# Two-layer transformer: differential attention, state-space and Fourier mixing, modulated feed-forward

A Trainium2 kernel in Tile, and a series of changes to it. Each change is traced through the code, then its result is given.

`run` loops over two layers, and each layer runs `in_proj`, `attention`, `out_proj` and `ffn`, while generators such as `mixers`, `glu` and `mod_pe` are advanced between their steps as filler work. Most large products split fp32 values into a high and a low `F32R` part, and TensorE accumulates the partial products in PSUM. In `attention`, `scores` computes two maps per head into `C` (context keys) and `S` (sequence keys), VectorE takes the negated maxima into `mx`, and ScalarE applies `AF.Exp`; `combine` and `values` then mix the maps and multiply by `V`. Tiles come from tagged pools with a fixed number of slots, and a slot is handed on when every access to its tile is finished. The framework derives the semaphores from tile accesses and tracks PSUM accesses by bank.

## The inputs

The reference program's inputs, by name, type and shape:

~~~text
x: float32 [1, 1024, 1024]
c: float32 [1, 1024]
ctx: float32 [1, 256, 1024]
c_ctx: float32 [1024]
w_mod: float32 [2, 1024, 6144]
b_mod: float32 [2, 6144]
g_norm1: float32 [2, 1024]
w_in: float32 [2, 1024, 2048]
g_qnorm: float32 [2, 64]
g_knorm: float32 [2, 64]
lam_q1: float32 [2, 64]
lam_k1: float32 [2, 64]
lam_q2: float32 [2, 64]
lam_k2: float32 [2, 64]
g_subln: float32 [2, 128]
ssm_a_re: float32 [2, 2, 16, 64]
ssm_a_im: float32 [2, 2, 16, 64]
ssm_log_dt: float32 [2, 2, 16]
ssm_b_re: float32 [2, 2, 16, 64, 16]
ssm_b_im: float32 [2, 2, 16, 64, 16]
ssm_c_re: float32 [2, 2, 16, 16, 64]
ssm_c_im: float32 [2, 2, 16, 16, 64]
ssm_d: float32 [2, 256]
w_glu: float32 [2, 256, 256]
b_glu: float32 [2, 256]
w_fnet: float32 [2, 4, 64, 64]
w_out: float32 [2, 1024, 1024]
g_norm2: float32 [2, 1024]
w_ff1: float32 [2, 1024, 4096]
w_ff2: float32 [2, 4096, 1024]
~~~

## The kernel

This version passes the check below. Parts that the changes do not touch are left out, as marked.

~~~python
import math
from itertools import chain
from contextlib import ExitStack, contextmanager, nullcontext
import numpy as np
import concourse.bacc as bacc
import concourse.bass as bass
import concourse.tile as tile
from concourse import mybir
from concourse.bass_utils import run_bass_kernel_spmd
from concourse.masks import make_identity
F32 = mybir.dt.float32
F32R = mybir.dt.float32r
BF16 = mybir.dt.bfloat16
I32 = mybir.dt.int32
AF = mybir.ActivationFunctionType
ALU = mybir.AluOpType
AX = mybir.AxisListType
DEPTH = 2
D = 1024
SEQ = 1024
CTX = 256
TOK = SEQ + CTX
NH = 4
DH = 64
SG = 16
SN = 64
SP = 16
NCH = TOK // 8
FF = 4096
EPS = 1e-6
KD = D // 128
GROUPS = ((0, 512), (512, 512), (1024, 256))
_INS = ('x', 'c', 'ctx', 'c_ctx', 'w_mod', 'b_mod', 'g_norm1', 'w_in', 'g_qnorm', 'g_knorm',
# ... lines 34 to 58 left out
class Block:
    def __init__(self, ctx, tc, io, out):
        self.tc, self.nc, self.io, self.out = tc, tc.nc, io, out
        self.pools = {}
        self.n = 0
        self.smtag = 'sm'
        ctx.enter_context(self.scope(cst=1, psm=1, s5=16, kv=4, w4=8, r2=3, t2=4))
        self.pools['pd'] = ctx.enter_context(tc.tile_pool(name='pd', bufs=1, space=bass.MemoryType.DRAM))
    @contextmanager
    def scope(self, psum=None, **bufs):
        old = dict(self.pools)
        with ExitStack() as ctx:
            for n, b in bufs.items():
                self.pools[n] = ctx.enter_context(self.tc.tile_pool(name=self.nm(n + '_'), bufs=b, reuse_waits='tile'))
            for n, b in (psum or {}).items():
                self.pools[n] = ctx.enter_context(self.tc.tile_pool(
                    name=self.nm(n + '_'), bufs=b, space=bass.MemoryType.PSUM, reuse_waits='tile'))
            yield
        self.pools = old
    def dense(self, f, **bufs):
        return self.scope(psum={'b': 8 - f, 'f': f}, **bufs)
    def nm(self, s):
        self.n += 1
        return f'{s}{self.n}'
    def tl(self, pool, shape, dt=F32):
        return self.pools[pool].tile(list(shape), dt, tag=pool, name=self.nm(pool + '_t'))
    def s5(self, shape, dt=F32):
        return self.tl('s5', shape, dt)
    def w4(self, shape, dt=F32):
        return self.tl('w4', shape, dt)
    def r2(self, shape=(128, 512), dt=F32):
        return self.tl('r2', shape, dt)
    def t2(self, shape=(128, 512), dt=F32):
        return self.tl('t2', shape, dt)
    def bg(self, shape, dt=F32):
        return self.tl('bg', shape, dt)
    def pb(self, shape=(128, 512)):
        return self.tl('b', shape)
    def pf(self, shape=(128, 512)):
        return self.tl('f' if 'f' in self.pools else 'b', shape)
    def psmall(self, shape, tag, bufs, dt=F32):
        return self.pools['psm'].tile(list(shape), dt, tag=tag, name=self.nm(tag), bufs=bufs)
    def sm(self, cols, dt=F32):
        return self.psmall([128, 32], self.smtag, 5, dt)[:, 0:cols]
    def c1(self, shape, name, dt=F32):
        return self.pools['cst'].tile(list(shape), dt, tag=name, name=self.nm(name))
    def dram(self, shape, name):
        return self.pools['pd'].tile(list(shape), F32, tag=name, name=name)
    def rsqrt(self, x, y, n):
        self.nc.gpsimd.tensor_tensor(y, x, self.mhalf[:, 0:n], ALU.pow)
# ... lines 109 to 122 left out
    def cmul(self, eng, o, a, b, t):
        eng.tensor_tensor(t[0], a[0], b[0], ALU.mult)
        eng.tensor_tensor(t[1], a[1], b[1], ALU.mult)
        eng.tensor_tensor(t[2], a[0], b[1], ALU.mult)
        eng.tensor_tensor(t[3], a[1], b[0], ALU.mult)
        eng.tensor_tensor(o[0], t[0], t[1], ALU.subtract)
        eng.tensor_tensor(o[1], t[2], t[3], ALU.add)
    def split(self, raw, h, l, eng=None):
        self.nc.scalar.copy(h, raw)
        (eng or self.nc.vector).tensor_tensor(l, raw, h, ALU.subtract)
    def load_raw(self):
# ... lines 134 to 167 left out
        return raw, rows, bm, scr, ab
    def setup(self, rows, bm):
        nc, io = self.nc, self.io
        self.idn = self.c1([128, 128], 'idn')
# ... lines 172 to 208 left out
    def lambdas(self):
# ... lines 210 to 215 left out
        for j in range(2):
            nc.vector.tensor_tensor(pr[:, j], lam[:, 2 * j], lam[:, 2 * j + 1], ALU.mult)
        s = self.sm(4)
        nc.vector.reduce_sum(s.rearrange('p (j l) -> p j l', j=2), pr, axis=AX.X)
        e = self.sm(4)
        self.exp_exact(e, s, 4)
        self.nlam = self.c1([128, 2], 'nlam')
        nc.vector.tensor_tensor(self.nlam, e[:, 2:4], e[:, 0:2], ALU.subtract)
        self.lam0 = [0.8 - 0.6 * math.exp(-0.3 * l) for l in range(DEPTH)]
# ... lines 225 to 227 left out
    def xtiles(self):
        t = [self.tl('kv', [128, 2, TOK]) for _ in range(4)]
        return [t[k // 2][:, k % 2] for k in range(KD)]
    def load_x(self, raws):
        nc, io = self.nc, self.io
        X = self.xtiles()
        ssq = self.c1([128, 10], 'ssq0')
        rb = []
        for g, (s, w) in enumerate(GROUPS):
            nt = w // 128
            raw = raws[g * 4:g * 4 + nt]
            for t, r in enumerate(raw):
                jk = self.tl('qk', [128, D], BF16)
                nc.scalar.activation(jk, r, AF.Square, accum_out=ssq[:, g * 4 + t:g * 4 + t + 1])
            for k in range(KD):
                p = self.pb()
                for t in range(nt):
                    nc.tensor.transpose(p[:, t * 128:(t + 1) * 128], raw[t][:, k * 128:(k + 1) * 128], self.idn)
                if k % 2:
                    nc.vector.tensor_copy(X[k][:, s:s + w], p[:, :w])
                else:
                    nc.scalar.copy(X[k][:, s:s + w], p[:, :w])
        ms, rs = self.sm(10), self.sm(10)
        nc.vector.tensor_scalar(ms, ssq, 1.0 / D, EPS, ALU.mult, ALU.add)
        self.rsqrt(ms, rs, 10)
        for g, (s, w) in enumerate(GROUPS):
            rb.append(self.norm_rb(rs[:, g * 4:], w))
        return X, rb
    def mod_apply(self, l, j0, nb, pv):
        nc = self.nc
        mod = self.mod[l][:, j0:j0 + nb, :]
        bs = self.bmod[:, l, j0:j0 + nb].unsqueeze(2).to_broadcast([128, nb, 2])
        nc.vector.tensor_tensor(mod, pv[:, :, 0:2], bs, ALU.add)
        if pv.shape[2] == 4:
            nc.vector.tensor_tensor(mod, pv[:, :, 2:4], mod, ALU.add)
        for m, gn in ((1, self.gn1), (4, self.gn2)):
            lo, hi = max(j0, m * 8), min(j0 + nb, m * 8 + 8)
            if lo < hi:
                nc.vector.scalar_tensor_tensor(self.am[l][m // 4][:, lo - m * 8:hi - m * 8], self.mod[l][:, lo:hi, :], 1.0,
                                               gn[:, l, lo - m * 8:hi - m * 8].unsqueeze(2).to_broadcast([128, hi - lo, 2]),
                                               ALU.add, ALU.mult)
    def mod_first(self, l):
        nc, io = self.nc, self.io
        cs = self.c1([128, KD, 4], 'cs', F32R)
        cf = self.cf = self.c1([128, KD, 4], 'cf')
        ca = self.cact.rearrange('p v k -> p k v')
        nc.vector.memset(cf, 0.0)
        nc.vector.tensor_copy(cf[:, :, 0:2], ca)
        nc.scalar.copy(cs[:, :, 0:2], ca)
        nc.vector.tensor_tensor(cs[:, :, 2:4], ca, cs[:, :, 0:2], ALU.subtract)
        for b in range(2):
            ps = [self.pf((4, 512)) for _ in range(2)]
            for k in range(KD):
                raw = self.s5([128, 1024])
                self.fetched = nc.sync.dma_start(raw, io['w_mod'][l, k * 128:(k + 1) * 128, b * 1024:(b + 1) * 1024])
                if k % 2 == 0:
                    for j in range(2):
                        nc.tensor.matmul(ps[j], cf[:, k], raw[:, j * 512:j * 512 + 512], start=(k == 0), stop=(k == KD - 1))
                    continue
                w = [self.w4([128, 1024], F32R) for _ in range(2)]
                nc.scalar.copy(w[0], raw)
                (nc.gpsimd if k % 3 == 1 and b * KD + k < 13 else nc.vector).tensor_tensor(w[1], raw, w[0], ALU.subtract)
                for j in range(2):
                    for e in range(2):
                        nc.tensor.matmul(ps[j], cs[:, k], w[e][:, j * 512:j * 512 + 512],
                                         start=(k == 0 and e == 0), stop=(k == KD - 1 and e == 1))
            pt = self.pb((128, 8, 4))
            for j in range(2):
                o = self.tl('qk', (4, 512))
                (nc.scalar.copy, nc.vector.tensor_copy)[j](o, ps[j])
                for i in range(4):
                    nc.tensor.transpose(pt[:, j * 4 + i], o[:, i * 128:i * 128 + 128], self.idn[0:4, 0:4])
            self.mod_apply(l, b * 8, 8, pt)
    def mod_rest(self, l, blocks, wt, at, dve, n=512, gate=False):
        nc, io = self.nc, self.io
        nb = n // 128
        def reduce(b, acc):
            if gate:
                r = self.sm(8).rearrange('p (i v) -> p i v', v=2)
                for v in range(2):
                    p = self.pf((128, 4, 128))
                    for i in range(nb):
                        nc.tensor.transpose(p[:, i], acc[v][:, i * 128:i * 128 + 128], self.idn)
                    nc.vector.reduce_sum(r[:, :, v], p, axis=AX.X)
                self.mod_apply(l, b * nb, nb, r)
                return
            p = self.pf((128, nb, 2))
            for i in range(nb):
                for v in range(2):
                    nc.tensor.matmul(p[:, i, v:v + 1], acc[v][:, i * 128:i * 128 + 128], self.ones[:, 0:1],
                                     start=(i + v == 0), stop=(i + v == nb), skip_group_check=True)
            self.mod_apply(l, b * nb, nb, p)
        prev = None
        for b in blocks:
            if n < 512 and prev is not None:
                reduce(*prev)
                prev = None
            acc = [at([128, n]) for _ in range(2)]
            for k in range(KD):
                w = wt([128, n])[:, 0:n]
                with self.tc.issue_after(self.fetched.ins) if gate else nullcontext():
                    nc.sync.dma_start(w, io['w_mod'][l, k * 128:(k + 1) * 128, b * n:(b + 1) * n])
                for v in range(2):
# ... lines 331 to 336 left out
                    else:
                        pr = (w if v else wt([128, n])[:, 0:n]) if k else acc[v]
                        nc.gpsimd.tensor_tensor(pr, w, c.to_broadcast([128, n]), ALU.mult)
                        if k:
                            nc.gpsimd.tensor_tensor(acc[v], acc[v], pr, ALU.add)
                if k % 2 == 1:
                    yield
                if prev is not None and k == 3:
                    reduce(*prev)
                    prev = None
# ... lines 347 to 350 left out
    def mod_pe(self, l, blocks):
        nc, io = self.nc, self.io
        bursts = [(b, hf) for b in blocks for hf in range(2)]
        def load(i):
            b, hf = bursts[i]
            ws = []
            for q in range(4):
                w = self.tl('t2' if i % 2 else ('r2', 'r2', 'r2', 'mw')[q], [128, 512])
                nc.sync.dma_start(w, io['w_mod'][l, (hf * 4 + q) * 128:(hf * 4 + q + 1) * 128, b * 512:b * 512 + 512])
                ws.append(w)
            return ws
        nxt = load(0)
        yield
        for i, (b, hf) in enumerate(bursts):
            ws = nxt
            if i + 1 < len(bursts):
                nxt = load(i + 1)
            if hf == 0:
                o = self.bg((2, 2, 512))
            p = self.pb((2, 512))
            for q in range(4):
                nc.tensor.matmul(p, self.cf[:, hf * 4 + q, 0:2], ws[q], start=(q == 0), stop=(q == 3))
            nc.scalar.copy(o[:, hf], p)
            yield
            if hf:
                pt = self.pb((128, 4, 4))
                for j in range(4):
                    for e in range(2):
                        nc.tensor.transpose(pt[:, j, 2 * e:2 * e + 2], o[:, e, j * 128:j * 128 + 128], self.idn[0:2, 0:2])
                self.mod_apply(l, b * 4, 4, pt)
                yield
    def norm_rb(self, rs, w):
        nc = self.nc
        dg = self.t2()
        for t in range(w // 128):
            nc.vector.tensor_scalar(dg[:, t * 128:(t + 1) * 128], self.idn, rs[:, t:t + 1], None, ALU.mult)
        rb = self.pb()
        nc.tensor.matmul(rb[:, :w], self.ones, dg[:, :w], start=True, stop=True)
        return rb
    def norm_stats(self, X, s, w):
        nc = self.nc
        nt = w // 128
        acc = []
        for k in range(KD):
            q = self.tl('acc' if k == 1 else 't2', (128, 512))
# ... lines 396 to 398 left out
            else:
                a, eng = (acc[1], nc.gpsimd) if k in (3, 5) else (acc[0], nc.vector)
                eng.tensor_tensor(a[:, :w], a[:, :w], q[:, :w], ALU.add)
                if k == KD - 1:
                    nc.vector.tensor_tensor(acc[0][:, :w], acc[0][:, :w], acc[1][:, :w], ALU.add)
            yield
        ps = self.pb((128, nt))
        for t in range(nt):
            nc.tensor.matmul(ps[:, t:t + 1], acc[0][:, t * 128:(t + 1) * 128], self.ones[:, 0:1],
                             start=(t == 0), stop=(t == nt - 1), skip_group_check=True)
        ms, rs = self.sm(nt), self.sm(nt)
        nc.vector.tensor_scalar(ms, ps, 1.0 / D, EPS, ALU.mult, ALU.add)
        self.rsqrt(ms, rs, nt)
        yield
        yield self.norm_rb(rs, w)
    def norm(self, X, H, L, s, w, A, B):
        for rb in self.norm_stats(X, s, w):
            yield
        self.norm_apply(X, H, L, s, w, rb[:, :w], A, B)
        yield
    def norm_apply(self, X, H, L, s, w, rb, A, B):
        nc = self.nc
        v = 0 if s < SEQ else 1
        for k in range(KD):
            t = self.t2()
            nc.vector.scalar_tensor_tensor(t[:, :w], X[k][:, s:s + w], A[:, k, v:v + 1], rb, ALU.mult, ALU.mult)
            nc.scalar.activation(H[k][:, s:s + w], t[:, :w], AF.Identity, bias=B[:, k, v:v + 1])
            if k in (1, 4):
                nc.scalar.activation(t[:, :w], t[:, :w], AF.Identity, bias=B[:, k, v:v + 1])
                nc.gpsimd.tensor_tensor(L[k][:, s:s + w], t[:, :w], H[k][:, s:s + w], ALU.subtract)
            else:
                nc.vector.scalar_tensor_tensor(L[k][:, s:s + w], t[:, :w], B[:, k, v:v + 1], H[k][:, s:s + w],
                                               ALU.add, ALU.subtract)
    def norm1(self, X, rb):
        with self.tc.high_priority():
            self.mod_first(0)
        H, L = self.pairs()
        for s, w in ((0, 256), (256, 256), (512, 512), (1024, 256)):
            o = s % 512
            self.norm_apply(X, H, L, s, w, rb[s // 512][:, o:o + w], self.am[0][0], self.mod[0][:, 0:8, :])
        return H, L
    def pairs(self):
        t = [self.s5([128, TOK], F32R) for _ in range(2 * KD)]
        return t[0:4] + t[8:12], t[4:8] + t[12:16]
    def spill(self, X):
        for k in range(KD):
            self.nc.sync.dma_start(self.XD[k], X[k])
    def rope_tables(self, l):
# ... lines 447 to 451 left out
        for j, n in enumerate(('g_qnorm', 'g_knorm')):
            g = self.c1([128, 64], f'g{j}')
            nc.sync.dma_start(g, io[n][l:l + 1, :].to_broadcast([128, 64]))
            if j == 0:
                nc.vector.tensor_scalar(g, g, DH ** -0.5, None, ALU.mult)
            self.gq.append(g)
            gs = self.c1([128, 64], 'gs')
            nc.vector.tensor_scalar(gs[:, 0:32], g[:, 32:64], -1.0, None, ALU.mult)
            nc.vector.tensor_copy(gs[:, 32:64], g[:, 0:32])
# ... lines 461 to 464 left out
            self.rope.append(tb)
    def qk_post(self, p, j, t, dst):
        nc = self.nc
        v = nc.vector
# ... lines 469 to 471 left out
        nc.scalar.activation(sq, p, AF.Square)
        ss, rs = self.sm(8), self.sm(8)
        v.reduce_sum(ss, sq, axis=AX.X)
        v.tensor_scalar(ss, ss, 1.0 / DH, EPS, ALU.mult, ALU.add)
        self.rsqrt(ss, rs, 8)
        if t < 8:
            tc, ts = (self.rope[j][:, h, t].unsqueeze(1).to_broadcast([128, 8, 64]) for h in range(2))
            v.tensor_tensor(dst, n, tc, ALU.mult)
            halves = [x.rearrange('p h (s d) -> p h s d', s=2) for x in (sq, n, ts)]
            v.tensor_tensor(halves[0], halves[1][:, :, ::-1], halves[2], ALU.mult)
            v.tensor_tensor(dst, dst, sq, ALU.add)
        else:
            v.tensor_tensor(dst, n, self.gq[j].unsqueeze(1).to_broadcast([128, 8, 64]), ALU.mult)
        v.tensor_tensor(dst, dst, rs.unsqueeze(2).to_broadcast([128, 8, 64]), ALU.mult)
    def stack(self, dst, x):
        nc = self.nc
        p = self.pb((128, 4, 128))
        for h in range(NH):
            nc.tensor.transpose(p[:, h], x[:, 2 * h:2 * h + 2].rearrange('p m d -> p (m d)'), self.idn)
        st = [self.t2((128, 4, 128), F32R) for _ in range(2)]
        self.split(p, *st)
        for e in range(2):
            nc.sync.dma_start(dst[e], st[e].bitcast(F32))
    def in_weights(self, l, j, ks=range(KD), eng=None):
        W = []
        for k in ks:
            r = self.r2()
            self.fetched = self.nc.sync.dma_start(r, self.io['w_in'][l, k * 128:(k + 1) * 128, j * 512:(j + 1) * 512])
            w = self.w4([128, 2, 512], F32R)
            self.split(r, w[:, 0], w[:, 1], eng)
            W.append(w)
        return W
    def in_proj(self, l, H, L, V, W0, pre):
# ... lines 505 to 507 left out
        for j in (3, 1, 0):
            W = W0 if j == 3 else self.in_weights(l, j)
            for t in range(10):
                if last and t >= 8 and j == 0:
                    continue
                if j == 3 and t and pre is not None:
                    next(pre, None)
                cols = 256 if (last and t >= 8 and j == 3) else 512
                ts = slice(t * 128, (t + 1) * 128)
                p = self.pb()
                n = 0
                for k in range(KD):
# ... lines 520 to 522 left out
                if j < 2:
                    q = self.tl('qk', (128, 8, 64))
                    self.qk_post(p.rearrange('p (h d) -> p h d', h=8), j, t, q)
                    late.append(([self.KD[:, e, :, ts].rearrange('h p c -> p h c') if j else
                                  self.QD[t, e].rearrange('p (h c) -> p h c', h=NH) for e in range(2)], q))
                else:
                    f = self.t2()
                    nc.scalar.copy(f[:, :cols], p[:, :cols])
                    if t < 8:
                        nc.sync.dma_start(self.UF[0:SEQ].rearrange('(p i) c -> i p c', i=8)[7 - t], f)
                    else:
                        for i4 in range(4):
                            r = SEQ + (15 - t - (t - 8) * 3 - i4) * 32
                            nc.sync.dma_start(self.UF[r:r + 32, 0:cols], f[i4 * 32:i4 * 32 + 32, :cols])
                if len(late) > 2:
                    self.stack(*late.pop(0))
                yield
        W = self.in_weights(l, 2)
        for half in range(2):
            for t in range(10):
                ts = slice(t * 128, (t + 1) * 128)
                p = self.pb()
                n = 0
                for k in range(4 * half, 4 * half + 4):
# ... lines 547 to 550 left out
                    if t % 5 == 0:
                        V.append(self.tl('kv', [128, 5, 512]))
                    nc.scalar.copy(V[t // 5][:, t % 5], p)
                else:
                    v = V[t // 5][:, t % 5]
                    nc.vector.tensor_tensor(v, v, p, ALU.add)
                if t % 2 and late:
                    self.stack(*late.pop(0))
                if t % 2:
                    yield
    def attention(self, l, V):
        nc = self.nc
        ST = []
        def load_k(h):
            ST.append([self.s5([128, TOK], F32R) for _ in range(2)])
            for m in range(2):
                for e in range(2):
                    nc.sync.dma_start(ST[h][m][e * 64:e * 64 + 64].bitcast(F32), self.KD[h, e, m * 64:m * 64 + 64])
        def load_q(t, pool='qs'):
            QS = [self.tl(pool, [128, 2, 4, 128], F32R) for _ in range(2)]
            for e in range(2):
                src = self.QD[t, e].rearrange('(m d) c -> d m c', m=2)
                for r in range(2):
                    dst = QS[e][r * 64:r * 64 + 64].rearrange('p m h c -> p m (h c)')
                    nc.sync.dma_start(dst.bitcast(F32), src)
            return QS
        def scores(h, t, QS, n):
            full = t < 8
            def product(dst, m, a, b):
                for e in range(2):
                    nc.tensor.matmul(dst, QS[e][:, m, h], ST[h][m][:, a:b], start=(e == 0), stop=(e == 1))
            C = self.pb((128, 2, CTX))
            for m in range(2):
                product(C[:, m], m, SEQ, TOK)
            mx = self.psmall([128, 2, 2], 'mx', 4)
            sm = self.psmall([128, 2, 2], 'es', 5)
            nc.vector.tensor_reduce(mx[:, :, 0], C, AX.X, ALU.max, negate=True)
            PR = [E[m][n % 4] for m in range(2)]
            for m in range(2):
                if full:
                    S = self.tl('s', [128, SEQ])
                    for a in (0, 512):
                        product(S[:, a:a + 512], m, a, a + 512)
                    nc.vector.tensor_reduce(mx[:, m, 1:2], S, AX.X, ALU.max, negate=True)
                    nc.vector.tensor_tensor(mx[:, m, 0:1], mx[:, m, 0:1], mx[:, m, 1:2], ALU.min)
                    nc.scalar.activation(PR[m][:, 0:SEQ], S, AF.Exp, bias=mx[:, m, 0:1], accum_out=sm[:, m, 1:2])
                nc.scalar.activation(PR[m][:, SEQ:TOK], C[:, m], AF.Exp, bias=mx[:, m, 0:1], accum_out=sm[:, m, 0:1])
            if full:
                nc.vector.tensor_tensor(sm[:, :, 0], sm[:, :, 0], sm[:, :, 1], ALU.add)
            return PR, sm
        def combine(h, t, PR, sm):
            k0 = 0 if t < 8 else SEQ
            r = self.psmall([128, 2], 'rr', 4)
            nc.vector.reciprocal(r, sm[:, :, 0])
            nc.vector.scalar_tensor_tensor(r[:, 1:2], sm[:, 0, 0:1], r[:, 1:2], self.nlam[:, l:l + 1], ALU.mult, ALU.mult)
            k1 = TOK - (512 if l else 0)
            nc.vector.scalar_tensor_tensor(PR[0][:, k0:k1], PR[1][:, k0:k1], r[:, 1:2], PR[0][:, k0:k1], ALU.mult, ALU.add)
            if k1 < TOK:
                nc.gpsimd.tensor_scalar(PR[1][:, k1:], PR[1][:, k1:], r[:, 1:2], None, ALU.mult)
                nc.gpsimd.tensor_tensor(PR[0][:, k1:], PR[0][:, k1:], PR[1][:, k1:], ALU.add)
            return PR[0], r[:, 0:1]
        def values(h, t, PR, r0, AX4, ssq, n):
            WT = WTS[n % 2]
            full = t < 8
            po = self.pb((128, 384))
            o = po[:, 256:384]
            for s, w in ((SEQ, CTX), (0, 512), (512, 512))[:3 if full else 1]:
                p = po[:, 0:256] if s == SEQ else self.pb()
                for c in range(0, w, 128):
                    nc.tensor.transpose(p[:, c:c + 128], PR[:, s + c:s + c + 128], self.idn)
                nc.scalar.copy(WT[:, s:s + w], p[:, :w])
            ks = (8, 9, 0, 1, 2, 3, 4, 5, 6, 7)[:10 if full else 2]
            for c, kt in enumerate(ks):
                nc.tensor.matmul(o, WT[:, kt * 128:(kt + 1) * 128], V[kt // 5][:, kt % 5, h * 128:(h + 1) * 128],
                                 start=(c == 0), stop=(c == len(ks) - 1))
            nc.vector.tensor_scalar(AX4[:, h], o, r0, None, ALU.mult)
            jk = self.tl('jk', [128, 128])
            nc.scalar.activation(jk, AX4[:, h], AF.Square, accum_out=ssq[:, h:h + 1])
            if h == NH - 1:
                ms, rs = self.sm(4), self.sm(4)
                nc.vector.tensor_scalar(ms, ssq, 1.0 / 128, EPS, ALU.mult, ALU.add)
                self.rsqrt(ms, rs, 4)
                nc.gpsimd.tensor_tensor(AX4, AX4, rs.unsqueeze(2).to_broadcast([128, NH, 128]), ALU.mult)
        def finish(t, AX4, pool='ot'):
            p = self.pb((128, 4, 128))
            for a in range(NH):
                nc.tensor.transpose(p[:, a], AX4[:, a], self.idn)
            OT = self.tl(pool, [128, 4, 128])
            nc.scalar.activation(OT, p, AF.Copy, scale=self.gsub[:, l:l + 1])
            nc.sync.dma_start(self.MD[0:NH, :, t * 128:(t + 1) * 128].rearrange('h p c -> p h c'), OT)
        pend, done = [], []
        load_k(0)
        order = range(8) if l == DEPTH - 1 else (0, 1, 2, 8, 3, 4, 9, 5, 6, 7)
        nxt = load_q(0, 'w4')
        for h in range(1, NH):
            load_k(h)
        E = [[self.s5([128, TOK]) for _ in range(4)] for _ in range(2)]
        ww = self.tl('kv', [128, 2, TOK])
        WTS = [ww[:, i] for i in range(2)]
        for i, t in enumerate(order):
            QS = nxt
            if i + 1 < len(order):
                nxt = load_q(order[i + 1])
            AX4 = self.tl('ax' if i + 1 < len(order) else 't2', [128, 4, 128])
            ssq = self.psmall([128, 4], 'ssq', 3)
            for h in range(NH):
# ... lines 657 to 671 left out
    def ssm_setup(self, scr, raw):
        nc, io = self.nc, self.io
        v = nc.vector
        N = 32
# ... lines 676 to 706 left out
        PW = self.bg([128, 9, 2, N])
# ... lines 708 to 735 left out
        for l in range(2):
            ls = slice(l * 16, l * 16 + 16)
            PT = self.bg([128, 2, 8, 2, SG])
# ... lines 739 to 742 left out
        WT = self.tl('pt', [128, 26, 2, N])
# ... lines 744 to 753 left out
        for l in range(2):
            for b in (0, 4):
                WS = self.tl('pu', [128, 4, 52, 2])
                nc.scalar.copy(WS, WT[:, :, :, l * 16 + b * 2:l * 16 + b * 2 + 8].rearrange('p k j (b g) -> p b (k j) g', g=2))
                nc.sync.dma_start(self.WD[l][b:b + 4].rearrange('b p k j g -> p b (k j g)'), WS.rearrange('p b k g -> p b (k g)'))
    def ssm_weights(self, l, dma):
# ... lines 760 to 774 left out
        BB = self.bg([128, 2, SG, SP])
# ... lines 776 to 778 left out
        CC = self.bg([128, 2, SG, SP])
# ... lines 780 to 787 left out
    def ssm_params(self, l, eng, eng2):
        nc = self.nc
        PT = self.tl('pt', [128, 2, 8, 2, SG])
        nc.sync.dma_start(PT, self.TD[l])
        lo, hi = slice(0, 64), slice(64, 128)
        for b in range(8):
# ... lines 794 to 796 left out
            BW = self.tl('bw', [128, 264])
            BC = BW[:, 0:160].rearrange('p (e g q) -> p e g q', e=5, g=2)
            WT = BW[:, 160:264].rearrange('p (k j g) -> p j g k', k=26, j=2)
# ... lines 800 to 806 left out
            BV = self.bg([128, 2, 2, 128])
            R = self.bg([128, 2, 2, 128])
# ... lines 809 to 818 left out
            VT = self.tl('bh' if 'bh' in self.pools else 'bg', [128, 2, 2, 128])
# ... lines 820 to 824 left out
            KF = self.tl('bh' if 'bh' in self.pools else 'bg', [16, 2, 15 * SP])
# ... lines 826 to 843 left out
            TB = self.tl('bh' if 'bh' in self.pools else 'bg', [128, 2, 2, NCH])
# ... lines 845 to 858 left out
    def ssm(self, l):
# ... lines 860 to 863 left out
        HH = work[:, 0]
        ut = self.tl('kv', [128, 2560])
        U = ut[:, 0:2048].rearrange('c (j f) -> c j f', j=8)
# ... lines 867 to 869 left out
        def x1(i, part=128):
            return work[0:part, 1, 2 * i:2 * i + 2]
        def states(b):
            g0 = b * 2
            PA = self.tl('pa', [128, 2, 5, 128])
# ... lines 875 to 880 left out
            CS = self.bg([128, 2, 2, NCH])
# ... lines 882 to 884 left out
            UC = x1(2, 32)[:, :, 0:128]
            UM = ut[:, 2048:2304].rearrange('c (g f) -> c g f', g=2)
# ... lines 887 to 893 left out
            UT = x1(b % 2)
            nc.scalar.copy(UT, p)
            VS = self.bg([128, 2, 2, NCH])
# ... lines 897 to 916 left out
            S = VS
# ... lines 918 to 955 left out
    def glu(self, l):
        nc, io = self.nc, self.io
        last = l == DEPTH - 1
        c0 = 32 if last else 0
        hh = self.tl('kv', [128, 2, 8, NCH])
        hT = [hh[:, b] for b in range(2)]
        for b in range(2):
            nc.sync.dma_start(hT[b][:, :, c0:], self.HD[b * 8:b * 8 + 8, :, :, c0:].rearrange('g q i c -> (g q) i c'))
        wg = self.w4((128, 2, 256))
        nc.sync.dma_start(wg, io['w_glu'][l].rearrange('(k p) c -> p k c', p=128))
        for o in range(2):
            for (s, w) in GROUPS[:2 if last else 3]:
                hv = [hT[k][:, s // 128:s // 128 + 4, 32:160] if s < SEQ else hT[k][:, :, 0:32] for k in range(2)]
                sh = (128, 4, 128) if s < SEQ else (128, 8, 32)
                z = self.pb(sh)
                for k in range(2):
                    nc.tensor.matmul(z, wg[:, k, o * 128:o * 128 + 128], hv[k], start=(k == 0), stop=(k == 1))
                th = self.w4(sh)
                nc.scalar.activation(th, z, AF.Tanh, bias=self.bgl[:, l, o:o + 1])
                nc.vector.scalar_tensor_tensor(th, th, 1.0, hv[o], ALU.add, ALU.mult)
                nc.sync.dma_start(self.MD[4 + o][:, s:s + w], th.rearrange('p a b -> p (a b)'))
            yield
    def fnet(self, l):
# ... lines 979 to 991 left out
        BD = self.tl('fb', [128, 2, 256])
        nc.vector.tensor_copy(BD.rearrange('p h c -> p (h c)'), p.rearrange('p h s c -> p (h s c)'))
        MM = self.tl('kv', [128, 2, TOK])
        M = [MM[:, b] for b in range(2)]
# ... lines 996 to 1011 left out
        for hf in range(2):
            X = [self.bg([128, 512]) for _ in range(2)]
            for e in range(2):
                nc.scalar.copy(X[e], ps[hf][e])
            P, Q = self.pf((128, 2, 256)), self.pf((128, 2, 256))
# ... lines 1017 to 1033 left out
        if not last:
# ... lines 1035 to 1038 left out
            for hf in range(2):
# ... lines 1040 to 1042 left out
                X = self.bg([128, 512])
# ... lines 1044 to 1053 left out
    def out_proj(self, l, fill):
        nc, io = self.nc, self.io
        groups = GROUPS if l < DEPTH - 1 else ((0, 512), (512, 256), (768, 256))
        X = self.xtiles()
        H, L = self.pairs()
        wo = io['w_out'][l].rearrange('(k p) c -> p k c', p=128)
        def mix(g):
            s, w = groups[g]
            for k in range(KD):
                r = self.r2()
                nc.sync.dma_start(r[:, :w], self.MD[k][:, s:s + w])
                self.split(r[:, :w], H[k][:, s:s + w], L[k][:, s:s + w])
        def weights(c):
            W = [self.tl('w4' if c < 4 else 'wo', [128, KD, 128], F32R) for _ in range(2)]
            for a in range(2):
                r = self.r2((128, 4, 128))
                nc.sync.dma_start(r, wo[:, a * 4:a * 4 + 4, c * 128:(c + 1) * 128])
                self.split(r, W[0][:, a * 4:a * 4 + 4], W[1][:, a * 4:a * 4 + 4])
            return W
        W = {0: weights(0)}
# ... lines 1074 to 1100 left out
    def ffn(self, l, X, H, L, pre, fill, tail):
# ... lines 1102 to 1106 left out
        def up(f):
            W = [self.w4([128, KD, 128], F32R) for _ in range(2)]
            for a in range(2):
                r = self.r2((128, 4, 128))
                self.fetched = nc.sync.dma_start(r, w1[:, a * 4:a * 4 + 4, f * 128:(f + 1) * 128])
                self.split(r, W[0][:, a * 4:a * 4 + 4], W[1][:, a * 4:a * 4 + 4])
            return W
        def first(W, hid, g):
            s, w = GROUPS[g]
            p = self.pb()
            q = 0
            for k in range(KD):
                for a, b in ((0, H), (0, L), (1, H)):
                    nc.tensor.matmul(p[:, :w], W[a][:, k], b[k][:, s:s + w], start=(q == 0), stop=(q == 23))
                    q += 1
            t = self.t2()
            nc.scalar.activation(t[:, :w], p[:, :w], AF.Relu)
            nc.vector.tensor_tensor(t[:, :w], p[:, :w], t[:, :w], ALU.mult)
            self.split(t[:, :w], hid[0][:, s:s + w], hid[1][:, s:s + w])
        def down(f):
            W = [self.w4([128, D], F32R) for _ in range(2)]
            for a in range(2):
                r = self.r2()
                nc.sync.dma_start(r, w2[f * 128:(f + 1) * 128, a * 512:(a + 1) * 512])
                self.split(r, W[0][:, a * 512:(a + 1) * 512], W[1][:, a * 512:(a + 1) * 512])
            return W
        def second(parts, c, g):
            s, w = GROUPS[g]
            cs = slice(c * 128, (c + 1) * 128)
            p = self.pb()
            n = 3 * len(parts)
            for q in range(n):
                hid, W = parts[q // 3]
                a, b = ((0, 0), (0, 1), (1, 0))[q % 3]
                nc.tensor.matmul(p[:, :w], W[a][:, cs], hid[b][:, s:s + w], start=(q == 0), stop=(q == n - 1))
            xs = X[c][:, s:s + w]
            nc.vector.scalar_tensor_tensor(xs, p[:, :w], self.mod[l][:, 40 + c, g // 2:g // 2 + 1], xs, ALU.mult, ALU.add)
# ... lines 1144 to 1200 left out
    def store_part(self, X, o, i, a, copy):
        p = self.pb()
        for k in range(4):
            self.nc.tensor.transpose(p[:, k * 128:(k + 1) * 128], X[a * 4 + k][:, i * 128:(i + 1) * 128], self.idn)
        copy(o[:, a * 512:(a + 1) * 512], p)
    def norm_next(self, l, X, H, L, W0):
        norms = [self.norm(X, H, L, s, w, self.am[l][0], self.mod[l][:, 0:8, :]) for s, w in GROUPS]
        with self.scope(acc=1):
# ... lines 1209 to 1227 left out
    def step(self, gen, n=1):
        old, self.smtag = self.smtag, 'smf'
        for _ in range(n):
            next(gen, None)
        self.smtag = old
    def mixers(self, l):
        if l == 0:
            with self.scope(pt=1, bh=2, bw=2):
                yield from self.ssm_params(0, self.nc.gpsimd, self.nc.vector)
        with self.scope(fb=1, ft=2):
            yield from self.fnet(l)
        with self.scope(pa=2):
            yield from self.ssm(l)
    def early(self, l):
        with self.scope(bg=3, ac=4):
            yield from self.mod_rest(l, range(12), self.bg, lambda z: self.tl('ac', z), lambda b, v: True, gate=True)
        with self.scope(bg=4, bw=1, pt=1):
            self.ssm_weights(l, self.nc.sync)
            yield
            yield from self.ssm_params(l, self.nc.gpsimd, self.nc.gpsimd)
    def run(self):
        W0 = [None] * DEPTH
        tail = None
        for l in range(DEPTH):
            with self.dense(4, bg=7, qk=3, rope=1, rt=2):
                fill = self.mixers(l)
                if l == 0:
                    raw, rows, bm, scr, ab = self.load_raw()
                    self.setup(rows, bm)
                    self.smtag = 'smf'
                    with self.scope(pt=1, pu=2):
                        self.ssm_setup(scr, ab)
                    self.smtag = 'sm'
                    X, rb = self.load_x(raw)
                    H, L = self.norm1(X, rb)
                    with self.tc.issue_after(self.fetched.ins):
                        W0[0] = self.in_weights(0, 3, range(KD), self.nc.gpsimd)
                    with self.tc.issue_after(self.fetched.ins):
                        self.spill(X)
                    self.smtag = 'smf'
                    self.ssm_weights(0, self.nc.sync)
                    self.lambdas()
                    self.smtag = 'sm'
                V = []
                self.rope_tables(l)
                for n, _ in enumerate(self.in_proj(l, H, L, V, W0[l], tail)):
                    if n >= (9 if l else 0):
                        self.step(fill)
                self.step(fill, 1000)
            with self.scope(psum={'s': 2, 'b': 4}, qs=4, ax=3, ot=2, jk=1, bg=1, mw=1):
                fill = [self.glu(l)]
                if l == 0:
                    fill.append(self.mod_pe(0, range(4, 12)))
                fill = chain(*fill)
                for n, _ in enumerate(self.attention(l, V)):
                    if n % 4:
                        self.step(fill)
                self.step(fill, 1000)
            with self.dense(1, wo=8, acc=1):
                fill = iter(())
                X, H, L, pre = self.out_proj(l, fill)
                self.step(fill, 100)
            with self.dense(2 - l, hid=4):
                fill = self.early(1) if l == 0 else iter(())
                tail = self.norm_next(1, X, H, L, W0) if l == 0 else self.store(X)
                self.ffn(l, X, H, L, pre, fill, tail)
def kernel(**inputs):
# ... lines 1295 to 1298 left out
    io = {n: nc.dram_tensor(f'in_{n}_dram', list(a.shape), F32, kind='ExternalInput').ap() for n, a in arrays.items()}
    shape = list(arrays['x'].shape)
    out = nc.dram_tensor('out_0_dram', shape, F32, kind='ExternalOutput').ap()
    with tile.TileContext(nc, schedule_with_timeline_sim=True) as tc, ExitStack() as ctx:
        Block(ctx, tc, io, out).run()
    if not nc.is_finalized():
        nc.finalize()
    res = run_bass_kernel_spmd(nc, [{f'in_{n}_dram': a for n, a in arrays.items()}], core_ids=[0])
    return res.results[0]['out_0_dram']
~~~

## The check

Each version is built for the chip and then run in the instruction-level simulator with its race detector on. The run must end, and the outputs must be finite and agree with the reference within bounds. A version can fail by a data race (a PSUM bank conflict among them), a semaphore race, a deadlock, NaN or inf, wrong values, a read of memory that it has not written, or a refusal by the build. The simulator fills memory that was never written with NaN and refuses most reads of bytes that still belong to an earlier tile. Tile gives a tile its slot at its first write; tiles of one tag take their slots in the order in which the code first writes them, while other ready work may be reordered; a deadlock over slots is found when the kernel is built.

## Change 1, to the kernel above

~~~diff
--- before.py
+++ after.py
@@ -563,37 +563,52 @@
         ST = []
         def load_k(h):
             ST.append([self.s5([128, TOK], F32R) for _ in range(2)])
-            for m in range(2):
-                for e in range(2):
-                    nc.sync.dma_start(ST[h][m][e * 64:e * 64 + 64].bitcast(F32), self.KD[h, e, m * 64:m * 64 + 64])
+            for e in range(2):
+                nc.sync.dma_start(ST[h][e].bitcast(F32), self.KD[h, e])
         def load_q(t, pool='qs'):
-            QS = [self.tl(pool, [128, 2, 4, 128], F32R) for _ in range(2)]
+            QS = [self.tl(pool, [128, 4, 128], F32R) for _ in range(2)]
             for e in range(2):
-                src = self.QD[t, e].rearrange('(m d) c -> d m c', m=2)
-                for r in range(2):
-                    dst = QS[e][r * 64:r * 64 + 64].rearrange('p m h c -> p m (h c)')
-                    nc.sync.dma_start(dst.bitcast(F32), src)
+                nc.sync.dma_start(QS[e].bitcast(F32), self.QD[t, e].rearrange('p (h c) -> p h c', h=NH))
             return QS
         def scores(h, t, QS, n):
             full = t < 8
-            def product(dst, m, a, b):
-                for e in range(2):
-                    nc.tensor.matmul(dst, QS[e][:, m, h], ST[h][m][:, a:b], start=(e == 0), stop=(e == 1))
             C = self.pb((128, 2, CTX))
-            for m in range(2):
-                product(C[:, m], m, SEQ, TOK)
+            if full:
+                S = self.tl('s', [128, 2, SEQ])
+                S = [S[:, m] for m in range(2)]
             mx = self.psmall([128, 2, 2], 'mx', 4)
             sm = self.psmall([128, 2, 2], 'es', 5)
-            nc.vector.tensor_reduce(mx[:, :, 0], C, AX.X, ALU.max, negate=True)
             PR = [E[m][n % 4] for m in range(2)]
-            for m in range(2):
-                if full:
-                    S = self.tl('s', [128, SEQ])
-                    for a in (0, 512):
-                        product(S[:, a:a + 512], m, a, a + 512)
-                    nc.vector.tensor_reduce(mx[:, m, 1:2], S, AX.X, ALU.max, negate=True)
-                    nc.vector.tensor_tensor(mx[:, m, 0:1], mx[:, m, 0:1], mx[:, m, 1:2], ALU.min)
-                    nc.scalar.activation(PR[m][:, 0:SEQ], S, AF.Exp, bias=mx[:, m, 0:1], accum_out=sm[:, m, 1:2])
+            def product(m, a, q):
+                e, f = ((0, 0), (1, 0), (0, 1))[q]
+                r = slice(m * 64, m * 64 + 64)
+                b = min(a + 512, SEQ) if a < SEQ else TOK
+                dst = S[m][:, a:b] if a < SEQ else C[:, m]
+                return nc.tensor.matmul(dst, QS[e][r, h], ST[h][f][r, a:b], start=(q == 0), stop=(q == 2))
+            rows = [[(0, SEQ, q) for q in range(3)], []]
+            if full:
+                rows[0] += [(0, a, q) for a in (0, 512) for q in range(3)]
+                rows[1] += [(1, a, q) for a in (0, 512) for q in range(3)]
+            rows[1] += [(1, SEQ, q) for q in range(3)]
+            at = [0, 0]
+            while rows[0] or rows[1]:
+                m = 0 if rows[0] and (rows[1][0][1] == SEQ or at[0] <= at[1]) else 1
+                x = rows[m].pop(0)
+                at[m] += 288 if x[1] == SEQ else 544
+                ins = product(*x)
+                if full and x[:2] != (1, SEQ) and x != (0, SEQ, 0):
+                    self.tc.keep_in_program_order(ins)
+                if x == (0, SEQ, 2):
+                    nc.vector.tensor_reduce(mx[:, 0, 0:1], C[:, 0], AX.X, ALU.max, negate=True)
+            if full:
+                nc.vector.tensor_reduce(mx[:, 1, 1:2], S[1], AX.X, ALU.max, negate=True)
+            nc.vector.tensor_reduce(mx[:, 1, 0:1], C[:, 1], AX.X, ALU.max, negate=True)
+            for m in ((1, 0) if full else ()):
+                if m == 0:
+                    nc.vector.tensor_reduce(mx[:, m, 1:2], S[m], AX.X, ALU.max, negate=True)
+                nc.vector.tensor_tensor(mx[:, m, 0:1], mx[:, m, 0:1], mx[:, m, 1:2], ALU.min)
+                nc.scalar.activation(PR[m][:, 0:SEQ], S[m], AF.Exp, bias=mx[:, m, 0:1], accum_out=sm[:, m, 1:2])
+            for m in (1, 0):
                 nc.scalar.activation(PR[m][:, SEQ:TOK], C[:, m], AF.Exp, bias=mx[:, m, 0:1], accum_out=sm[:, m, 0:1])
             if full:
                 nc.vector.tensor_tensor(sm[:, :, 0], sm[:, :, 0], sm[:, :, 1], ALU.add)
@@ -1274,7 +1289,7 @@
                     if n >= (9 if l else 0):
                         self.step(fill)
                 self.step(fill, 1000)
-            with self.scope(psum={'s': 2, 'b': 4}, qs=4, ax=3, ot=2, jk=1, bg=1, mw=1):
+            with self.scope(psum={'s': 1, 'b': 4}, qs=4, ax=3, ot=2, jk=1, bg=1, mw=1):
                 fill = [self.glu(l)]
                 if l == 0:
                     fill.append(self.mod_pe(0, range(4, 12)))
~~~

`attention` now loads `QS` and `ST` with both maps stacked on partitions, computes scores as three 64-row products interleaved between maps, and holds both maps' `S` in one `s` buffer. Two things are to be checked: whether `(1, SEQ, 0)` starts in the bank of `C` only after `(0, SEQ, 2)` completes, and whether each `S` slot is released under the order that `keep_in_program_order` fixes.

`C` is one 2 KiB bank. Map 0 uses partitions 0-63 and map 1 uses 64-127, two row tiles that the Trainium skill (PSUM — Partial Sum Buffer) bars from one bank at once unless software orders them. When `full`, (0, SEQ, 2) is the fifth of 18 products, and `rows[1][0][1] == SEQ` empties `rows[0]` before (1, SEQ, 0), the sixteenth. Otherwise they are third and fourth of six. Directly after (0, SEQ, 2) stands the VectorE reduce of `C[:, 0]`. It waits for that product to complete, and (1, SEQ, 0), a TensorE write to the same bank, waits for the reduce.

`S` takes 8 KiB, four banks, in one slot; `'b': 4` takes the other four. (1, 0, 0) writes `S` first, and products two to fifteen are pinned. Release needs two reduces and two `AF.Exp`, and the bias for map 1 needs (1, SEQ, 2). That product is unpinned and writes only `C`, which this call already holds. All these lines precede the next call's first write of `S`, so no circle forms.

Verdict: it passes the check.

Result: the version passed the check.

## Change 2, on top of change 1

~~~diff
--- before.py
+++ after.py
@@ -573,9 +573,7 @@
         def scores(h, t, QS, n):
             full = t < 8
             C = self.pb((128, 2, CTX))
-            if full:
-                S = self.tl('s', [128, 2, SEQ])
-                S = [S[:, m] for m in range(2)]
+            S = [self.tl('s', [128, SEQ]) for _ in range(2)] if full else None
             mx = self.psmall([128, 2, 2], 'mx', 4)
             sm = self.psmall([128, 2, 2], 'es', 5)
             PR = [E[m][n % 4] for m in range(2)]
@@ -590,14 +588,12 @@
                 rows[0] += [(0, a, q) for a in (0, 512) for q in range(3)]
                 rows[1] += [(1, a, q) for a in (0, 512) for q in range(3)]
             rows[1] += [(1, SEQ, q) for q in range(3)]
-            at = [0, 0]
+            at, last = [0, 0], None
             while rows[0] or rows[1]:
-                m = 0 if rows[0] and (rows[1][0][1] == SEQ or at[0] <= at[1]) else 1
+                m = 0 if rows[0] and (not full or not rows[1] or at[0] <= at[1]) else 1
                 x = rows[m].pop(0)
                 at[m] += 288 if x[1] == SEQ else 544
-                ins = product(*x)
-                if full and x[:2] != (1, SEQ) and x != (0, SEQ, 0):
-                    self.tc.keep_in_program_order(ins)
+                product(*x)
                 if x == (0, SEQ, 2):
                     nc.vector.tensor_reduce(mx[:, 0, 0:1], C[:, 0], AX.X, ALU.max, negate=True)
             if full:
@@ -1289,7 +1285,7 @@
                     if n >= (9 if l else 0):
                         self.step(fill)
                 self.step(fill, 1000)
-            with self.scope(psum={'s': 1, 'b': 4}, qs=4, ax=3, ot=2, jk=1, bg=1, mw=1):
+            with self.scope(psum={'s': 2, 'b': 4}, qs=4, ax=3, ot=2, jk=1, bg=1, mw=1):
                 fill = [self.glu(l)]
                 if l == 0:
                     fill.append(self.mod_pe(0, range(4, 12)))
~~~

`scores` now takes two separate `S` tiles from two `s` buffers, alternates the two maps by running cost alone when `full`, and drops `keep_in_program_order`. Two things are to be checked: whether the two `S` tiles can take and release the `s` slots in first-write order, and whether `(1, SEQ, 0)` starts in the bank of `C` only after `(0, SEQ, 2)` and the reduce of `C[:, 0]`.

Each `S` tile is 4 KiB, two banks; `'s': 2` takes four banks and `'b': 4` the other four. When `full`, the second product, (1, 0, 0), first writes `S[1]`, and the sixth, (0, 0, 0), first writes `S[0]`; every full call repeats that order. Each tile's release needs its reduce and its `AF.Exp`, whose bias needs the reduce of its half of `C`. The last product behind these, (1, SEQ, 2), writes only `C`, which this call holds. All of them precede the next call's first write of `s`, so the slots pass on without a circle.

When `full`, (0, SEQ, 2) is fifth and (1, SEQ, 0) fifteenth, chosen at costs 3584 against 3264. Otherwise `not full` empties `rows[0]` first, and they are third and fourth. The VectorE reduce of `C[:, 0]` is written between them: it waits for (0, SEQ, 2), and (1, SEQ, 0), writing the same bank from TensorE, waits for it. Products that may now pass one another write different banks, since each 512-column part of `S` is one bank, and one bank's accesses keep code order.

Verdict: it passes the check.

Result: the version passed the check.

## Change 3, on top of change 2

~~~diff
--- before.py
+++ after.py
@@ -593,17 +593,20 @@
                 m = 0 if rows[0] and (not full or not rows[1] or at[0] <= at[1]) else 1
                 x = rows[m].pop(0)
                 at[m] += 288 if x[1] == SEQ else 544
-                product(*x)
+                ins = product(*x)
                 if x == (0, SEQ, 2):
-                    nc.vector.tensor_reduce(mx[:, 0, 0:1], C[:, 0], AX.X, ALU.max, negate=True)
-            if full:
-                nc.vector.tensor_reduce(mx[:, 1, 1:2], S[1], AX.X, ALU.max, negate=True)
-            nc.vector.tensor_reduce(mx[:, 1, 0:1], C[:, 1], AX.X, ALU.max, negate=True)
+                    last = ins
+                if x == (1, SEQ, 0):
+                    self.tc.add_manual_dep(ins.ins, last.ins.name, mybir.DependencyInfo(
+                        mybir.DependencyClass.Sync, mybir.DependencyReason.DATA), reason='bank')
             for m in ((1, 0) if full else ()):
-                if m == 0:
-                    nc.vector.tensor_reduce(mx[:, m, 1:2], S[m], AX.X, ALU.max, negate=True)
+                nc.vector.tensor_reduce(mx[:, m, 1:2], S[m], AX.X, ALU.max, negate=True)
+                if m:
+                    nc.vector.tensor_reduce(mx[:, :, 0], C, AX.X, ALU.max, negate=True)
                 nc.vector.tensor_tensor(mx[:, m, 0:1], mx[:, m, 0:1], mx[:, m, 1:2], ALU.min)
                 nc.scalar.activation(PR[m][:, 0:SEQ], S[m], AF.Exp, bias=mx[:, m, 0:1], accum_out=sm[:, m, 1:2])
+            if not full:
+                nc.vector.tensor_reduce(mx[:, :, 0], C, AX.X, ALU.max, negate=True)
             for m in (1, 0):
                 nc.scalar.activation(PR[m][:, SEQ:TOK], C[:, m], AF.Exp, bias=mx[:, m, 0:1], accum_out=sm[:, m, 0:1])
             if full:
~~~

`scores` now reduces both halves of `C` in one instruction after the products, and adds a manual dependency between `(1, SEQ, 0)` and `(0, SEQ, 2)`. Two things are to be checked: whether `mx[:, :, 0]` is written before every `ALU.min` and `AF.Exp` that reads it, and whether `add_manual_dep` makes `(1, SEQ, 0)` wait until `(0, SEQ, 2)` has completed.

When `full`, the loop starts with `m` equal to 1. It reduces `S[1]`, then `if m:` reduces all of `C` into `mx[:, :, 0]`, and only then come the first `ALU.min` and `AF.Exp`. The pass for `m == 0` finds its column written. When not `full`, the reduce stands before both `AF.Exp`. The first place holds.

(0, SEQ, 2) writes `C[:, 0]` from partitions 0-63 and (1, SEQ, 0) writes `C[:, 1]` from 64-127, both in one 2 KiB bank. In the version it starts from, a VectorE read of `C[:, 0]` stood between them and carried semaphore waits. Now `C` is read only after all products. The added edge has both ends on TensorE, and between two matmuls a dependency adds no wait: it gives only queue order, with (0, SEQ, 2) earlier. So (1, SEQ, 0) carries no wait.

The Trainium skill (PSUM — Partial Sum Buffer) leaves such row tiles to software. The first call already has two unordered writes to the bank of `C`; for `t >= 8` they are adjacent, and a chip can collide.

Verdict: it fails with a data race.

Result: the version failed with a data race.

~~~text
PsumBankConflict: PSUM bank conflict (core 0): PE WRITE(b_t774_3908) and the earlier PE WRITE(b_t774_3908) both use PSUM bank 4, partitions 0-31, and nothing orders them: the earlier instruction is PE instruction #1477 and engine PE is only synchronized with PE instructions through #1426. PSUM collision: two Tensor Engine matmuls from different row tiles (stationary operands at SBUF partitions 0 and 64, tiling mode 64x128) write the same PSUM bank quadrant (partitions 0-127 and 0-127) without ordering. The PE array runs different row tiles of one tiling mode concurrently; on trn2 this is NRT error 1004 (PSUM_COLLISION) at 4 or more fp32 columns per matmul and silently wrong sums at 1-2 columns. Order the two with a semaphore wait, or put them on different banks. (neuron-cc's scheduler fences such pairs, in a pass concourse does not run; Tile serializes the accesses to each PSUM bank.)
[cut]
~~~
